# Reordering work in the two-layer encoder trunk: score groups of the mixer's first unit, norm helpers on the scalar engine, split order after the mixer, and the overlap at expert-job boundaries

A Trainium2 kernel in raw Bass, reviewed for correctness before it was run.

## The reference

~~~python
import jax, jax.numpy as jnp
from jax import lax
import numpy as np
D_MODEL = 1024
BATCH = 1
SEQ = 256
DEPTH = 2
D_MIX = D_MODEL
GLA_HEADS = 4
GLA_DV = D_MIX // 2 // GLA_HEADS
GLA_DK = GLA_DV // 2
GLA_RANK = 16
GLA_GATE_NORM = 16.0
HG_HEADS = 4
HG_DK = 128
HG_DV = D_MIX // 2 // HG_HEADS
CHUNK = 64
D_FF_DENSE = 2816
N_EXPERTS = 8
TOP_K = 2
D_FF_EXPERT = 3584
PLE_DIM = 256
EPS = 1e-6
HEAD_EPS = 1e-5
F_MIN = 1e-6
GLA_QK = GLA_HEADS * GLA_DK
GLA_V = GLA_HEADS * GLA_DV
HG_K = HG_HEADS * HG_DK
HG_V = HG_HEADS * HG_DV
IN_SPLIT_SIZES = (GLA_QK, GLA_QK, GLA_V, GLA_V, GLA_RANK, GLA_RANK,
                  HG_K, HG_K, HG_K, HG_V, HG_V)
D_IN_PROJ = sum(IN_SPLIT_SIZES)
kernel_name = "hybrid_gla_hgrn2_moe_bidir_encoder"
def rmsnorm(x, w, eps=EPS):
    xf = x.astype(jnp.float32)
    y = xf * lax.rsqrt(jnp.mean(xf * xf, axis=-1, keepdims=True) + eps)
    return (y * w.astype(jnp.float32)).astype(x.dtype)
def to_heads(a, n_heads):
    b, s, _ = a.shape
    return a.reshape(b, s, n_heads, -1).transpose(0, 2, 1, 3)
def chunk_gla(q, k, v, log_g):
    bn, h, t, dk = q.shape
    dv = v.shape[-1]
    n = t // CHUNK
    def to_chunks(a):
        return jnp.moveaxis(a.reshape(bn, h, n, CHUNK, a.shape[-1]), 2, 0)
    mask = jnp.tril(jnp.ones((CHUNK, CHUNK), dtype=bool))[:, :, None]
    mask_f = mask.astype(jnp.float32)
    def step(state, inp):
        q_c, k_c, v_c, g_c = inp
        b = jnp.cumsum(g_c, axis=-2)
        o_inter = jnp.einsum('bhck,bhkv->bhcv', q_c * jnp.exp(b), state)
        diff = b[:, :, :, None, :] - b[:, :, None, :, :]
        decay = jnp.exp(jnp.where(mask, diff, 0.0)) * mask_f
        scores = jnp.einsum('bhtsk,bhsk->bhts', q_c[:, :, :, None, :] * decay, k_c)
        o = o_inter + jnp.einsum('bhts,bhsv->bhtv', scores, v_c)
        b_last = b[:, :, -1:, :]
        state = (jnp.exp(b_last[:, :, 0, :])[..., None] * state
                 + jnp.einsum('bhsk,bhsv->bhkv', k_c * jnp.exp(b_last - b), v_c))
        return state, o
    s0 = jnp.zeros((bn, h, dk, dv), jnp.float32)
    _, o = lax.scan(step, s0, (to_chunks(q), to_chunks(k), to_chunks(v), to_chunks(log_g)))
    return jnp.moveaxis(o, 0, 2).reshape(bn, h, t, dv)
def bidir_gla(q, k_f, k_b, v, g_f, g_b):
    flip = lambda a: jnp.flip(a, axis=2)
    bsz = q.shape[0]
    o = chunk_gla(jnp.concatenate([q, flip(q)], 0),
                  jnp.concatenate([k_f, flip(k_b)], 0),
                  jnp.concatenate([v, flip(v)], 0),
                  jnp.concatenate([g_f, flip(g_b)], 0))
    return o[:bsz] + flip(o[bsz:])
def gated_head_norm(o, gate, w):
    o = o * lax.rsqrt(jnp.mean(o * o, axis=-1, keepdims=True) + HEAD_EPS) * w.astype(jnp.float32)
    b, h, s, dv = o.shape
    o = o.transpose(0, 2, 1, 3).reshape(b, s, h * dv)
    return o * jax.nn.silu(gate)
def hgrn_forget(z, lb):
    f = lb + (1.0 - lb) * jax.nn.sigmoid(z)
    log_f = jnp.log(jnp.maximum(f, F_MIN))
    k = (1.0 - lb) * jax.nn.sigmoid(-z)
    return log_f, k
def swiglu(v, wg, wu, wd):
    return (jax.nn.silu(v @ wg) * (v @ wu)) @ wd
def moe_swiglu(v, w_router, wg, wu, wd):
    logits = (v @ w_router).astype(jnp.float32)
    probs = jax.nn.softmax(logits, axis=-1)
    top_w, top_i = lax.top_k(probs, TOP_K)
    top_w = top_w / jnp.sum(top_w, axis=-1, keepdims=True)
    gates = jnp.sum(jax.nn.one_hot(top_i, N_EXPERTS, dtype=jnp.float32) * top_w[..., None], axis=-2)
    y = jnp.zeros(v.shape, jnp.float32)
    for e in range(N_EXPERTS):
        y = y + gates[..., e:e + 1] * swiglu(v, wg[e], wu[e], wd[e]).astype(jnp.float32)
    return y.astype(v.dtype)
def setup_inputs(seed: int = 0) -> dict:
    key = jax.random.key(seed)
    ks = jax.random.split(key, 24)
    f32 = jnp.float32
    def nrm(k, shape, fan_in):
        return jax.random.normal(k, shape, f32) * (fan_in ** -0.5)
    def gain(k, shape):
        return 1.0 + 0.05 * jax.random.normal(k, shape, f32)
    n_dense = (DEPTH + 1) // 2
    n_moe = DEPTH // 2
    return {
        "x": jax.random.normal(ks[0], (BATCH, SEQ, D_MODEL), f32),
        "p": jax.random.normal(ks[1], (DEPTH, BATCH, SEQ, PLE_DIM), f32),
        "w_in": nrm(ks[2], (DEPTH, D_MODEL, D_IN_PROJ), D_MODEL),
        "gla_wg2": nrm(ks[3], (DEPTH, 2, GLA_RANK, GLA_QK), GLA_RANK),
        "gla_bg": 0.1 * jax.random.normal(ks[4], (DEPTH, 2, GLA_QK), f32),
        "hg_lb_logits": jax.random.normal(ks[5], (DEPTH, 2, HG_K), f32),
        "gla_onorm": gain(ks[6], (DEPTH, GLA_DV)),
        "hg_onorm": gain(ks[7], (DEPTH, HG_DV)),
        "w_out": nrm(ks[8], (DEPTH, D_MIX, D_MODEL), D_MIX),
        "norm_mix": gain(ks[9], (DEPTH, D_MODEL)),
        "norm_ffn": gain(ks[10], (DEPTH, D_MODEL)),
        "w_dense_gate": nrm(ks[11], (n_dense, D_MODEL, D_FF_DENSE), D_MODEL),
        "w_dense_up": nrm(ks[12], (n_dense, D_MODEL, D_FF_DENSE), D_MODEL),
        "w_dense_down": nrm(ks[13], (n_dense, D_FF_DENSE, D_MODEL), D_FF_DENSE),
        "w_router": nrm(ks[14], (n_moe, D_MODEL, N_EXPERTS), D_MODEL),
        "w_exp_gate": nrm(ks[15], (n_moe, N_EXPERTS, D_MODEL, D_FF_EXPERT), D_MODEL),
        "w_exp_up": nrm(ks[16], (n_moe, N_EXPERTS, D_MODEL, D_FF_EXPERT), D_MODEL),
        "w_exp_down": nrm(ks[17], (n_moe, N_EXPERTS, D_FF_EXPERT, D_MODEL), D_FF_EXPERT),
        "w_ple_proj": nrm(ks[18], (DEPTH, PLE_DIM, D_MODEL), PLE_DIM),
        "w_ple_gate": nrm(ks[19], (DEPTH, D_MODEL, D_MODEL), D_MODEL),
        "norm_ple": gain(ks[20], (DEPTH, D_MODEL)),
        "norm_final": gain(ks[21], (D_MODEL,)),
    }
def reference(x, p, w_in, gla_wg2, gla_bg, hg_lb_logits, gla_onorm, hg_onorm, w_out,
              norm_mix, norm_ffn, w_dense_gate, w_dense_up, w_dense_down, w_router,
              w_exp_gate, w_exp_up, w_exp_down, w_ple_proj, w_ple_gate, norm_ple,
              norm_final):
    f32 = jnp.float32
    offsets = np.cumsum(IN_SPLIT_SIZES)[:-1].tolist()
    lb_p = jax.nn.softmax(hg_lb_logits.astype(f32), axis=0)
    lb_all = jnp.cumsum(lb_p, axis=0) - lb_p[0:1]
    h = x
    for i in range(DEPTH):
        u = rmsnorm(h, norm_mix[i])
        proj = (u @ w_in[i]).astype(f32)
        (gq, gk, gv, gr, glr_f, glr_b,
         hq, hf_f, hf_b, hv, hr) = jnp.split(proj, offsets, axis=-1)
        wg2 = gla_wg2[i].astype(f32)
        bg = gla_bg[i].astype(f32)
        g_f = jax.nn.log_sigmoid(glr_f @ wg2[0] + bg[0]) / GLA_GATE_NORM
        g_b = jax.nn.log_sigmoid(glr_b @ wg2[1] + bg[1]) / GLA_GATE_NORM
        k_gla = to_heads(gk, GLA_HEADS)
        o_gla = bidir_gla(to_heads(gq, GLA_HEADS) * (GLA_DK ** -0.5), k_gla, k_gla,
                          to_heads(gv, GLA_HEADS),
                          to_heads(g_f, GLA_HEADS), to_heads(g_b, GLA_HEADS))
        y_gla = gated_head_norm(o_gla, gr, gla_onorm[i])
        lb = lb_all[i]
        log_f_f, k_f = hgrn_forget(hf_f, lb[0])
        log_f_b, k_b = hgrn_forget(hf_b, lb[1])
        o_hg = bidir_gla(to_heads(jax.nn.silu(hq), HG_HEADS) * (HG_DK ** -0.5),
                         to_heads(k_f, HG_HEADS), to_heads(k_b, HG_HEADS),
                         to_heads(hv, HG_HEADS),
                         to_heads(log_f_f, HG_HEADS), to_heads(log_f_b, HG_HEADS))
        y_hg = gated_head_norm(o_hg, hr, hg_onorm[i])
        mixed = jnp.concatenate([y_gla, y_hg], axis=-1).astype(h.dtype) @ w_out[i]
        h = h + mixed
        v = rmsnorm(h, norm_ffn[i])
        j = i // 2
        if i % 2 == 0:
            ffn = swiglu(v, w_dense_gate[j], w_dense_up[j], w_dense_down[j])
        else:
            ffn = moe_swiglu(v, w_router[j], w_exp_gate[j], w_exp_up[j], w_exp_down[j])
        h = h + ffn
        gate = jax.nn.sigmoid(rmsnorm(h, norm_ple[i]) @ w_ple_gate[i])
        h = h + (p[i] @ w_ple_proj[i]) * gate
    return rmsnorm(h, norm_final)
_drawn_inputs = setup_inputs
def setup_inputs(seed=0):
    import zlib
    import numpy as np
    out = dict(_drawn_inputs(seed))
    spreads = {}
    factors = {}
    for name, (base, spread) in spreads.items():
        noise = np.random.default_rng([zlib.crc32(name.encode()), seed]).standard_normal(out[name].shape)
        drawn = base * np.exp(spread * noise) if base else spread * noise
        out[name] = __import__('jax').numpy.asarray(drawn.astype(out[name].dtype))
    for name, factor in factors.items():
        out[name] = (out[name] * factor).astype(out[name].dtype)
    return out
~~~

## The kernel before

This version passed the check below.

Parts that the change does not touch are left out, as marked.

~~~python
from contextlib import ExitStack
import concourse.bass as bass
import numpy as np
from concourse import mybir
F32 = mybir.dt.float32
BF16 = mybir.dt.bfloat16
F32R = mybir.dt.float32r
I32 = mybir.dt.int32
U32 = mybir.dt.uint32
ACT = mybir.ActivationFunctionType
ALU = mybir.AluOpType
P = 128
D = 1024
T = 256
NT = T // P
KD = D // P
DEPTH = 2
EPS, HEAD_EPS, F_MIN = 1e-6, 1e-5, 1e-6
LN_F_MIN = -13.815510557964274
CHUNK = 64
RANK = 16
FF_DENSE, FF_EXPERT, NE, PLE = 2816, 3584, 8, 256
CAP = 128
NJMAX = NE + 3
FG = 256
RING = 6
SLOT = 2048
SPLIT_RING = 3
SUB = 8
SUB_SCALE = 2.0 ** -14
LEVELS = (8, 16, 32)
SPLIT = dict(gq=0, gk=256, gv=512, gr=1024, glr=1536, hq=1568, hff=2080, hfb=2592, hv=3104, hr=3616)
PROJ = [("gr", 0, "tok", "a"), ("gr", 1, "tok", "a"), ("hr", 0, "tok", "a"), ("hr", 1, "tok", "a"),
# ... lines 34 to 37 left out
PROJ_BANK = {(s[0], s[1]): (4 + n) % 8 for n, s in enumerate(PROJ)}
C_MIX, C_FFN, C_PLE, C_BG, C_LB, C_GON, C_HON, NROW = 0, 16, 32, 48, 56, 72, 74, 76
O_MASK = 0
O_ID = O_MASK + 7 * P
O_IOTA = O_ID + P
O_TRI = O_IOTA + P
O_ONE = O_TRI + P
O_RST = O_ONE + P
NCONST = O_RST + T
HEADS = [[(u, 64 * hh, 64, 2 * u + hh) for hh in range(2)] for u in range(2)] + \
        [[(u, 0, P, 4 + u - 2)] for u in range(2, 6)]
PAIRS = [[(hd, t) for hd in heads for t in range(NT)] for heads in HEADS]
GROUPS_OF = [2 * len(p) for p in PAIRS]
NGROUP = sum(GROUPS_OF)
GROUP0 = [sum(GROUPS_OF[:u]) for u in range(6)]
def shape_constants(np):
    c = np.zeros((P, NCONST), np.float32)
    s, t = np.arange(P)[:, None], np.arange(P)[None, :]
    same = lambda n: (s // n) == (t // n)
    masks = [same(SUB) * (s <= t) / SUB_SCALE ** 2, same(SUB) * (s >= t) / SUB_SCALE ** 2]
    for m in LEVELS + (CHUNK,):
        masks.append(same(2 * m) * ((s // m) != (t // m)))
    for n, m in enumerate(masks + [np.ones((P, P))]):
        c[:, O_MASK + n * P:O_MASK + (n + 1) * P] = m
# ... lines 62 to 97 left out
HIGH_ORDER = [("normT", 0, 4), ("pT", 0, 1), ("pT", 1, 1), ("yT", 0, 4), ("normT", 1, 4), ("normT", 2, 4),
              ("normT", 3, 4), ("yT", 1, 4), ("normT", 4, 4), ("normT", 5, 4)]
HIGH_BEFORE = {x[:2]: sum(y[2] for y in HIGH_ORDER[:i]) for i, x in enumerate(HIGH_ORDER)}
FIRST_PART = [D // 2, 3 * FG, D // 2, 3 * FG, 3 * FG, D // 2, 3 * FG]
def trunk_kernel(nc, x, p, w_in, gla_wg2, gla_bg, hg_lb_logits, gla_onorm, hg_onorm, w_out, norm_mix,
# ... lines 103 to 105 left out
    with ctx:
        def sb(name, shape, dt=F32):
            return ctx.enter_context(nc.sbuf_tensor(name, shape, dt))
        def sem(name):
            return ctx.enter_context(nc.semaphore(name))
        def shared(*sets):
            places = []
            for tiles in sets:
                with ExitStack() as scope:
                    places.append([scope.enter_context(nc.sbuf_tensor(name, shape, dt)) for name, shape, dt in tiles])
            size = max(sum(4 * int(np.prod(shape[1:])) for _, shape, _ in tiles) for tiles in sets)
            ctx.enter_context(nc.sbuf_tensor("place_of_" + sets[0][0][0], [P, size // 4], F32))
# ... lines 118 to 132 left out
        NF = G[:, 0, 0:4, :].rearrange("p a b -> p (a b)")
        CST = sb("CST", [P, NCONST])
        RV = sb("RV", [NROW, P])
        RC = sb("RC", [P, NROW])
        LB = sb("LB", [P, 4, 8])
        LBX = sb("LBX", [P, 6, 8])
        TOT = sb("TOT", [P, 2, 6, 4])
        EF = sb("EF", [P, 2, 6, 4])
        WG2 = sb("WG2", [2 * RANK, DEPTH, 2, T])
        GLT = sb("GLT", [2 * RANK, T])
        PIN = sb("PIN", [P, DEPTH, NT, PLE])
        PH = sb("PH", [P, DEPTH, 2, T], F32R)
        PL = sb("PL", [P, DEPTH, 2, T], F32R)
        WR = sb("WR", [P, KD, NE])
        WRH = sb("WRH", [P, KD, NE], F32R)
        WRL = sb("WRL", [P, KD, NE], F32R)
        STAT = sb("STAT", [P, 5, 7, NT])
        SCALE = sb("SCALE", [P, NT, P])
        WARM = sb("WARM", [P, 2])
        HST = sb("HST", [P, 4, 16])
        ZB = sb("ZB", [1, 512], BF16)
        RT = sb("RT", [P, 24, 16])
        IDX = sb("IDX", [P, NT, 8], U32)
        JC = sb("JC", [P, NJMAX + 1, 4])
        JF = sb("JF", [P, 16])
        JT = sb("JT", [P, 16], I32)
        PLACE = sb("PLACE", [P, NT])
        GATE = sb("GATE", [P, NT])
        psum = [ctx.enter_context(nc.psum_tensor(f"bank{i}", [P, 512], F32)) for i in range(8)]
# ... lines 162 to 244 left out
        ND = FF_DENSE // FG
        NG = FF_EXPERT // FG
        assert ND % 2 == 1 and NG % 2 == 0 and (3 * NG) % RING == 0
        UNITS = []
# ... lines 249 to 257 left out
        UE = len(UNITS)
        TAIL = [("pp", 1)] + [("pg", 1, n) for n in range(4)]
        NSMALL = 9
# ... lines 261 to 266 left out
        def decayed(L, u):
            last = U0[("in", L, "hv", 1)]
            return X2[:, :, :, :] if u % 3 == 2 else X[:, (last - 2 + u % 3) % SPLIT_RING, :, :, :]
        def masked_scores(L, n):
            slot = U0[("in", L, "hv", 1)] % SPLIT_RING
            return X[:, slot, 0:4, :, :].rearrange("p a d t -> p a (d t)")[:, n % 4, :]
        def head_output(head, t):
            c = 2 * t + head % 2
            return psum[head // 2][:, c * P:(c + 1) * P]
# ... lines 276 to 280 left out
        def _(sp):
            sp.dma_start(h[:, :, :], x[0].rearrange("(t p) d -> p t d", p=P)).then_inc(x_in, 16)
            small = [
                (CST[:, O_ID:], consts[:, O_ID:]),
# ... lines 285 to 314 left out
            for n, u in enumerate(UNITS):
# ... lines 316 to 319 left out
                if n == RING - 1:
                    sp.dma_start(CST[:, 0:O_ID], consts[:, 0:O_ID]).then_inc(masks_in, 16)
                    sp.wait_ge(zeroed, 1)
                    for L in range(DEPTH):
# ... lines 324 to 375 left out
        def _(pe):
# ... lines 377 to 386 left out
            ALL = slice(None)
# ... lines 388 to 392 left out
            def turn_norm(r, first_bank, before=None):
                pe.wait_ge(scale_ready, r + 1)
                for b in range(4):
# ... lines 396 to 402 left out
                    last.then_inc(filled, 1)
            def columns(bank, w, count=2, arrival=None):
                for c in range(count):
                    for k in range(KD):
# ... lines 407 to 410 left out
                return last
            def tokens(bank, w, act, kt=KD, at=slice(0, FG), arrival=None):
                for t in range(NT):
                    for k in range(kt):
# ... lines 415 to 447 left out
            def scan(L):
                data(pe, ("hv", 0, L))
                data(pe, ("hv", 1, L))
                waiting = []
                def scores(g, ins):
                    n = L * NGROUP + g
                    if n >= 4:
                        pe.wait_ge(masked, n - 3)
                    c = 0
                    for keys, k_ap, q_ap in ins:
                        last = mm(psum[4 + n % 4][keys, c * P:(c + 1) * P], k_ap, q_ap, start=True, stop=True)
                        c += keys.stop == P
                    last.then_inc(score_full, 1)
                def weighted(g, sources, head, t, first, final):
                    n = L * NGROUP + g
                    if g % 2:
                        pe.wait_ge(masked, n + 1)
                    else:
                        pe.wait_ge(summed, n // 2 + 1)
                    o = head_output(head, t)
                    for c, s in enumerate(sources):
                        last = mm(o, masked_scores(L, n)[:, c * P:(c + 1) * P], V[:, s, head * P:(head + 1) * P],
                                  start=(first and c == 0), stop=(final and c == len(sources) - 1),
                                  skip_group_check=True)
                    last.then_inc(av_done, 1)
                g = 0
                for u in range(6):
                    xb, n = decayed(L, u), L * 6 + u
                    pe.wait_ge(diag_ready, 2 * n + 2)
                    pe.wait_ge(decayed_ready, 10 * n + 4)
                    for (_, p0, kd, head), t in PAIRS[u]:
                        dims, at = slice(p0, p0 + kd), slice(t * P, (t + 1) * P)
                        cross = 1 - t
                        half = [slice(t * P, t * P + CHUNK), slice(t * P + CHUNK, (t + 1) * P)]
                        whole = slice(0, P)
                        groups = [[(whole, xb[dims, 1, d, at], xb[dims, 0, d, at]) for d in range(2)] +
                                  [(whole, xb[dims, s, 0, at], xb[dims, s, 1, at]) for s in (2, 3)],
                                  [(whole, xb[dims, 4, 0, at], xb[dims, 4, 1, at])] +
                                  [(slice(d * CHUNK, (d + 1) * CHUNK), xb[dims, 6, d, half[d]], xb[dims, 5, d, at])
                                   for d in range(2)] +
                                  [(whole, xb[dims, 7, cross, 0:P], xb[dims, 7, cross, P:2 * P])]]
                        for i, ins in enumerate(groups):
                            if i == 1:
                                pe.wait_ge(decayed_ready, 10 * n + 10)
                            scores(g, ins)
                            waiting.append((g, [[t, t], [t, t, 1 - t]][i], head, t, i == 0, i == 1))
                            g += 1
                            if len(waiting) > 2:
                                weighted(*waiting.pop(0))
                for w in waiting:
                    weighted(*w)
            def mix_out(L):
                for b in range(4):
                    pe.wait_ge(y_ready, 3 * L + max(b, 1))
                    transposes(psum[4 + b], lambda kk, t: hn[:, t, (2 * b + kk) * P:(2 * b + kk + 1) * P])
                for n in range(4):
                    tokens(psum[n], cols(split(U0[("out", L, n)])), (XH, XL),
                           arrival=("yT", L) if n == 0 else None).then_inc(filled, 1)
            def dense():
                for n in range(4):
# ... lines 508 to 511 left out
                def gate_up(half, n, further, free, arrival=None):
                    for c in range(2):
                        if free is not None:
                            pe.wait_ge((silu_ready, hs_ready)[c], free)
                        columns(psum[4 + c + 2 * half], cols(split(n + c, further)),
                                arrival=arrival if c == 0 else None).then_inc(gu_full[c], 1)
                def down(half, n, further, ready, final=False):
                    pe.wait_ge(hidden_ready, ready)
                    w = rows(split(n, further))
# ... lines 521 to 538 left out
            def route():
# ... lines 540 to 558 left out
                mm(bank[:, 16:24], ones, m[:, 0:8], start=True, stop=False)
                mm(bank[:, 16:24], ones, m[:, 8:16], start=False, stop=True).then_inc(filled, 1)
            def gather(j):
                pe.wait_ge(hn_ready, 2)
                pe.wait_ge(pick_ready, 2 * j + 2)
                for k in range(KD):
                    for t in range(NT):
                        for part in (NH, NL):
                            last = mm(psum[2 + k // 4][:, (k % 4) * P:(k % 4 + 1) * P],
                                      part[:, t, k * P:(k + 1) * P], PICK[:, t, :],
                                      start=(t == 0 and part is NH), stop=(t == NT - 1 and part is NL))
                    if k % 4 == 3:
                        last.then_inc(gather_full, 1)
            def job(j):
                base = NG * j
                further = 3 * NG * j
                pe.wait_ge(gathered, 2 * j + 2)
                for t in range(NT):
                    last = nc.tensor.transpose(psum[2][:, t * P:(t + 1) * P], PICK[:, t, :].bitcast(F32), ident)
                last.then_inc(pickT_full, 1)
                def gate_or_up(f, half, which, n, on, wait):
                    if wait:
                        pe.wait_ge((e_silu, e_hid)[which], base + f - 1)
                    w = cols(split(n, on))
                    for k in range(KD):
                        last = three(psum[4 + 2 * half + which][:, 0:FG], parts((VH, VL), ALL, k), parts(w, ALL, k),
                                     k == 0, k == KD - 1)
                    last.then_inc((e_gate, e_up)[which], 1)
                def turn(f, half, wait):
                    pe.wait_ge(e_hid, base + f + 1)
                    if wait:
                        pe.wait_ge(e_ht, base + f - 1)
                    for k in range(2):
                        last = nc.tensor.transpose(psum[2 + half][:, k * P:(k + 1) * P],
                                                   HS[:, half, k * P:(k + 1) * P], ident)
                    last.then_inc(e_ht_full, 1)
                def down(f, half, n, on, first=False, final=False):
                    pe.wait_ge(e_ht, base + f + 1)
                    w = rows(split(n, on))
# ... lines 598 to 600 left out
                                         parts(w, ALL, k, slice(c * 512, (c + 1) * 512)),
                                         first and k == 0, final and k == 1)
                    last.then_inc(e_down, 1)
                def step(f, half, n, on, wait, turn_wait=True, first=False):
                    gate_or_up(f, half, 0, n, on, wait)
                    turn(f - 1, 1 - half, turn_wait)
                    gate_or_up(f, half, 1, n + 1, on, wait)
                    down(f - 1, 1 - half, n + 2, on, first)
                pe.wait_ge(scat_done, 4 * j + 1)
                gate_or_up(0, 0, 0, UE, further, False)
                pe.wait_ge(scat_done, 4 * j + 2)
                gate_or_up(0, 0, 1, UE + 1, further, False)
                pe.wait_ge(scat_done, 4 * j + 4)
                pe.wait_ge(pickT_ready, j + 1)
                step(1, 1, UE + 2, further, False, turn_wait=False, first=True)
                step(2, 0, UE + 5, further, True, turn_wait=False)
                with pe.Fori(1, NG // 2 - 1) as i:
                    step(2 * i + 1, 1, UE + 2, further + RING * i, True)
                    step(2 * i + 2, 0, UE + 5, further + RING * i, True)
# ... lines 620 to 627 left out
                for t in range(NT):
                    for c in range(2):
                        bank, place = psum[4 + 2 * t + c][:, :], PICKT[:, t * P:(t + 1) * P]
                        mm(bank, place, YH[:, c * 512:(c + 1) * 512], start=True, stop=False)
                        mm(bank, place, YL[:, c * 512:(c + 1) * 512], start=False, stop=True).then_inc(scat_full, 1)
            def ple(L, base, further, jobs=0):
                first = 0 if L else 4
                if L:
                    pe.wait_ge(gathered, 2 * jobs + 2)
                w = rows(split(base, further))
                for n in range(4):
# ... lines 639 to 665 left out
        def _(act):
# ... lines 667 to 676 left out
            def scaled_high(name, first_bank, column):
                for b in range(4):
                    bank = take(name + (b,), first_bank + b)
                    for c in range(2):
                        col = column(2 * b + c)
                        last = fn(XH[:, 2 * b + c, :], bank[:, c * T:(c + 1) * T], ACT.Copy, scale=RC[:, col:col + 1])
                    last.then_inc(xh_ready, 1)
            def squares_of(r, part):
                c = (0, FIRST_PART[r], D)[part:part + 2]
                for t in range(NT):
                    fn(hn[:, t, c[0]:c[1]], h[:, t, c[0]:c[1]], ACT.Square,
                       accum_out=STAT[:, part, r, t:t + 1]).then_inc(squares, 1)
            def norm_first(r):
                if r == 0:
                    act.wait_ge(x_in, 16)
                else:
                    act.wait_ge(h_first, r)
                squares_of(r, 0)
            def norm_last(r):
                fn(WARM[:, 1:2], WARM[:, 0:1], ACT.Sqrt)
                if r:
                    act.wait_ge(h_ready, r)
                squares_of(r, 1)
                act.wait_ge(mean_ready, r + 1)
                fn(STAT[:, 4, r, :], STAT[:, 3, r, :], ACT.Sqrt).then_inc(root_ready, 1)
            def head_squares(L, bank, unit):
                act.wait_ge(av_done, L * NGROUP + GROUP0[unit] + GROUPS_OF[unit])
                for head in (2 * bank, 2 * bank + 1):
                    for t in range(NT):
                        n = 4 * bank + 2 * t + head % 2
                        fn(hn[:, t, head * P:(head + 1) * P], head_output(head, t), ACT.Square,
                           accum_out=HST[:, 0, n:n + 1]).then_inc(osq, 1)
            def mixer(L):
                last_unit = U0[("in", L, "hv", 1)]
# ... lines 711 to 759 left out
                act.wait_ge(omean, 2 * L + 1)
                fn(HST[:, 2, 0:12], HST[:, 1, 0:12], ACT.Sqrt).then_inc(oroot, 1)
                act.wait_ge(score_full, L * NGROUP + GROUP0[4])
                high(last_unit + 1)
                act.wait_ge(score_full, L * NGROUP + GROUP0[5])
                high(last_unit + 2)
                head_squares(L, 3, 5)
                act.wait_ge(omean, 2 * L + 2)
                fn(HST[:, 2, 12:16], HST[:, 1, 12:16], ACT.Sqrt).then_inc(oroot, 1)
                scaled_high(("yT", L), 4, lambda k: (C_GON if k < 4 else C_HON) + L)
                high(last_unit + 3)
# ... lines 771 to 775 left out
            def dense():
                first = U0[("dg", 0)]
                def step(f, half, turns, wait):
                    n = first + 3 * (f if isinstance(f, int) else 2 - half) + 2
                    act.wait_ge(gu_full[0], f + 1)
                    if wait:
                        act.wait_ge(hs_ready, f - 1)
                    fn(SG[:, half, :], psum[4 + 2 * half][:, :], ACT.Silu).then_inc(silu_ready, 1)
# ... lines 784 to 789 left out
                    act.wait_ge(hs_ready, f + 1)
                    if wait:
                        act.wait_ge(down_done, f - 1)
                    fn(HH[:, half, :], HS[:, half, :], ACT.Copy).then_inc(hh_ready, 1)
# ... lines 794 to 814 left out
            def job(j):
                base, jt = NG * j, 3 * NG // RING * j
                def silu(f, half, wait):
                    act.wait_ge(e_gate, base + f + 1)
                    if wait:
                        act.wait_ge(e_hid, base + f - 1)
                    fn(SG[:, half, 0:FG], psum[4 + 2 * half][:, 0:FG], ACT.Silu).then_inc(e_silu, 1)
                def turned(f, half, wait):
                    act.wait_ge(e_ht_full, base + f + 1)
                    if wait:
                        act.wait_ge(e_down, base + f - 1)
                    fn(HH[:, half, 0:FG], psum[2 + half][:, 0:FG], ACT.Copy).then_inc(e_hh, 1)
                def step(f, half, n, turns, wait, turned_wait):
                    silu(f, half, wait)
                    turned(f - 1, 1 - half, turned_wait)
                    high(UE + n, turns)
                    act.wait_ge(e_up, base + f + 1)
                    high(UE + n + 1, turns)
                    act.wait_ge(e_down, base + f)
                    high(UE + n + 2, turns)
                act.wait_ge(pickT_full, j + 1)
                fn(PICKT[:, :], psum[2][:, 0:T], ACT.Copy).then_inc(pickT_ready, 1)
                silu(0, 0, False)
# ... lines 838 to 863 left out
                    if n == 3:
                        norm_first(3 * L + 3)
                    bank = take(("pg", L, n), (4 if L else 0) + n)
                    if n >= 2:
                        data(act, ("pp", L, n - 2))
                    fn(SG[:, n % 2, :], bank[:, :], ACT.Sigmoid).then_inc(emptied["a"], 1)
                    if n < (1 if L else 3):
                        high(base + SPLIT_RING + 1 + n, turns)
            act.wait_ge(zeroed, 1)
            norm_first(0)
            norm_last(0)
            high(0)
            data(act, "rows")
            for L in range(DEPTH):
                if L:
                    norm_last(3 * L)
                    follow(("pg", 0, 3))
                scaled_high(("normT", 3 * L), 0, lambda k: C_MIX + KD * L + k)
                if L == 0:
                    for layer in range(DEPTH):
# ... lines 884 to 895 left out
                else:
                    act.wait_ge(filled, number["logitsT"][0])
                    for t in range(NT):
                        fn(NH[:, t, :], h[:, t, :], ACT.Copy, scale=STAT[:, 2, 4, t:t + 1]).then_inc(nh_ready, 1)
                    act.wait_ge(rt_shift, 1)
                    for t in range(NT):
                        fn(RT[:, 2, t * 8:(t + 1) * 8], RT[:, 1, t * 8:(t + 1) * 8], ACT.Exp,
                           accum_out=RT[:, 3, t:t + 1]).then_inc(rt_exp, 1)
                    gather_high(0)
                    act.wait_ge(table_ready, 1)
                    nj = NE + nc.scalar.value_load(JT[0:1, 15:16], min_val=0, max_val=NJMAX - NE)
                    with act.Fori(0, nj) as j:
                        job(j)
                    further = 3 * NG // RING * nj
                if L:
                    norm_first(5)
                    norm_last(5)
                ple(L, U0[("pp", 0)] if L == 0 else UE, further)
            norm_last(6)
        @block.gpsimd
        def _(pool):
            for L in range(DEPTH):
                for u in range(6):
                    n, xb = L * 6 + u, decayed(L, u)
                    def times(dst, src, other, ready):
                        pool.wait_ge(exp_ready, 10 * n + ready)
                        nc.gpsimd.tensor_tensor(dst, src, other, ALU.mult).then_inc(decayed_ready, 1)
                    for i, m in enumerate(LEVELS):
                        v = both_ways(xb, (2 + i) * 2 * T, m, 0)
# ... lines 925 to 929 left out
                    pool.wait_ge(edge_ready, 4 * L + 4)
                    pool.wait_ge(decayed_ready, 10 * n + 8)
                    o5, o6, o7 = (a * 2 * T for a in (5, 6, 7))
                    ef = u * 4
# ... lines 934 to 940 left out
        def _(dve):
            tt, ts, stt = nc.vector.tensor_tensor, nc.vector.tensor_scalar, nc.vector.scalar_tensor_tensor
            steps = [0]
            def link(ins):
                steps[0] += 1
                ins.then_inc(dve_step, 1)
                dve.wait_ge(dve_step, steps[0])
            def take(name, bank):
                dve.wait_ge(filled, number[name][0])
                return psum[bank]
            def low(n, further=0):
                dve.wait_ge(high_ready, n + 1 + further)
                s = n % SPLIT_RING
                tt(W[:, s, 1, :], ring[:, n % RING, :], W[:, s, 0, :].bitcast(F32), ALU.subtract).then_inc(split_ready, 1)
            def reciprocal_root(r):
                dve.wait_ge(squares, 4 * r + 4)
                link(tt(STAT[:, 2, r, :], STAT[:, 0, r, :], STAT[:, 1, r, :], ALU.add))
                ts(STAT[:, 3, r, :], STAT[:, 2, r, :], 1.0 / D, EPS, ALU.mult, ALU.add).then_inc(mean_ready, 1)
                dve.wait_ge(root_ready, r + 1)
                link(nc.vector.reciprocal(STAT[:, 2, r, :], STAT[:, 4, r, :]))
                if r < 6:
# ... lines 962 to 974 left out
            data(dve, "rows")
            def scaled_low(name, first_bank, column):
                for b in range(4):
                    dve.wait_ge(xh_ready, HIGH_BEFORE[name] + b + 1)
# ... lines 979 to 1000 left out
            def mixer(L):
# ... lines 1002 to 1010 left out
                def difference(u, part):
                    n, xb = L * 6 + u, decayed(L, u)
                    if part == 0:
                        if u >= 3:
                            dve.wait_ge(score_full, L * NGROUP + GROUP0[u - 2])
                        elif u < 2:
                            used(dve, ("in", L, *(("gv", 1), ("hv", 0))[u]))
# ... lines 1018 to 1101 left out
                        for t in range(NT):
                            n, c = 4 * bank + 2 * t + head % 2, head * P
                            last = stt(hn[:, t, c:c + P], head_output(head, t), HST[:, 3, n:n + 1],
                                       SR[:, t, c:c + P], ALU.mult, ALU.mult)
                    return last
                def mask(g):
                    n = L * NGROUP + g
                    if g == 0:
                        dve.wait_ge(masks_in, 16)
                    w = 384 if g % 2 else 512
                    dve.wait_ge(score_full, n + 1)
                    if n >= 4:
                        dve.wait_ge(av_done, n - 3)
                    tt(masked_scores(L, n)[:, 0:w], psum[4 + n % 4][:, 0:w], CST[:, O_MASK + (g % 2) * 512:][:, 0:w],
                       ALU.mult).then_inc(masked, 1)
                def add_up(g):
                    n = L * NGROUP + g
                    dve.wait_ge(masked, n + 1)
                    a = masked_scores(L, n)
                    tt(a[:, 0:256], a[:, 0:256], a[:, 256:512], ALU.add).then_inc(summed, 1)
                for u in range(6):
                    for g in range(GROUPS_OF[u]):
                        mask(GROUP0[u] + g)
                        if g % 2:
                            add_up(GROUP0[u] + g - 1)
                        if g == 1 and u < 5:
                            diagonal(u + 1)
                        if g < 4 and u < 4:
                            difference(u + 2, g)
                        if u == 5 and g == 2:
                            head_means(0, 12)
                dve.wait_ge(oroot, 2 * L + 1)
                link(nc.vector.reciprocal(HST[:, 3, 0:12], HST[:, 2, 0:12]))
                gated(0)
                gated(1).then_inc(y_ready, 1)
                gated(2).then_inc(y_ready, 1)
                head_means(12, 16)
                low(last_unit + 1)
                dve.wait_ge(oroot, 2 * L + 2)
                link(nc.vector.reciprocal(HST[:, 3, 12:16], HST[:, 2, 12:16]))
                gated(3).then_inc(y_ready, 1)
                low(last_unit + 2)
                scaled_low(("yT", L), 4, lambda k: (C_GON if k < 4 else C_HON) + L)
                low(last_unit + 3)
                for n in range(4):
                    two = take(("mix", L, n), n)[:, :].rearrange("p (a n) -> p a n", a=2)
                    hv = h[:, :, n * FG:(n + 1) * FG]
                    tt(hv, two, hv, ALU.add).then_inc(emptied["v"], 1)
                    if n > 1:
                        data(dve, ("mix", L, n))
                        nc.vector.memset(LBX[:, 0, 0:1], 0.0).then_inc((h_first, h_ready)[n - 2], 1)
                    if n < 3:
                        low(U0[("out", L, n)] + SPLIT_RING)
                reciprocal_root(3 * L + 1)
                low(U0[("out", L, 3)] + SPLIT_RING)
            def dense():
# ... lines 1158 to 1180 left out
                for c in range(2):
                    for t in range(NT):
                        hv = h[:, t, c * 512:(c + 1) * 512]
                        last = tt(hv, psum[2 * t + c][:, :], hv, ALU.add)
                    last.then_inc((h_first, h_ready)[c], 1)
                reciprocal_root(2)
                low(first + 3 * ND + 2)
            def route():
# ... lines 1189 to 1208 left out
                gates, picks = RT[:, 13, :], RT[:, 8, :]
                tt(picks, RT[:, 9, :], RT[:, 10, :], ALU.add).then_inc(rt_mask, 1)
                first, second = both(6, 1), both(6, 2)[:, :, 1:2]
                link(tt(RT[:, 3, 4:6].unsqueeze(2), first, second, ALU.add))
# ... lines 1213 to 1231 left out
            def further_jobs():
# ... lines 1233 to 1239 left out
                for e in range(NJMAX - NE):
# ... lines 1241 to 1247 left out
                    link(ts(JC[:, NE + e, 0:2], RT[:, 22, 0:2], -float(CAP), None, ALU.add))
                nc.vector.memset(LBX[:, 0, 0:1], 0.0).then_inc(scat_done, 4)
                nc.vector.tensor_copy(JT[:, :], JF[:, :]).then_inc(table_ready, 1)
                dve.wait_ge(table_ready, 1)
            def picks(j):
                nc.vector.tensor_copy(PLACE[:, :], JC[:, bass.ds(j, 1), 0:NT].rearrange("p a c -> p (a c)"))\
                    .then_inc(place_ready, 1)
# ... lines 1255 to 1257 left out
            def gather_low(j):
                for b in range(2):
                    dve.wait_ge(vh_ready, 2 * j + b + 1)
                    for k in range(4 * b, 4 * b + 4):
                        c = C_FFN + KD + k
                        last = stt(VL[:, k, :], psum[2 + b][:, (k % 4) * P:(k % 4 + 1) * P], RC[:, c:c + 1],
                                   VH[:, k, :].bitcast(F32), ALU.mult, ALU.subtract)
                    last.then_inc(gathered, 1)
            def job(j):
                base, further = NG * j, 3 * NG * j
                dve.wait_ge(scat_done, 4 * j + 4)
                nc.vector.tensor_copy(GATE[:, :], JC[:, bass.ds(j, 1), NT:2 * NT].rearrange("p a c -> p (a c)"))\
                    .then_inc(gate_ready, 1)
                def hidden(f, half, wait):
                    dve.wait_ge(e_silu, base + f + 1)
                    dve.wait_ge(e_up, base + f + 1)
                    if wait:
                        dve.wait_ge(e_ht_full, base + f - 1)
                    tt(HS[:, half, 0:FG], psum[5 + 2 * half][:, 0:FG], SG[:, half, 0:FG], ALU.mult).then_inc(e_hid, 1)
                def turned(f, half):
                    dve.wait_ge(e_hh, base + f + 1)
                    tt(HL[:, half, 0:FG], psum[2 + half][:, 0:FG], HH[:, half, 0:FG].bitcast(F32),
                       ALU.subtract).then_inc(e_ht, 1)
                def step(f, half, n, on, wait):
                    turned(f - 1, 1 - half)
                    low(UE + n, on)
                    hidden(f, half, wait)
                    low(UE + n + 1, on)
                    low(UE + n + 2, on)
                low(UE + 3, further)
                hidden(0, 0, False)
                low(UE + 4, further)
                step(1, 1, 5, further, False)
                step(2, 0, 8, further, True)
                with dve.Fori(1, NG // 2 - 1) as i:
                    step(2 * i + 1, 1, 5, further + RING * i, True)
                    step(2 * i + 2, 0, 8, further + RING * i, True)
                turned(NG - 2, 0)
                low(UE + 3 * NG - 1, further)
                hidden(NG - 1, 1, True)
                low(UE + 3 * NG, further)
                turned(NG - 1, 1)
                picks(j + 1)
                low(UE + 3 * NG + 1, further)
                for c in range(2):
                    cols_ = slice(c * 512, (c + 1) * 512)
                    dve.wait_ge(yh_ready, 2 * j + c + 1)
                    last = tt(YL[:, cols_], psum[c][:, :], YH[:, cols_].bitcast(F32), ALU.subtract)
                last.then_inc(ys_ready, 1)
                gather_low(j + 1)
                dve.wait_ge(gate_ready, j + 1)
                for t in range(NT):
                    for c in range(2):
                        dve.wait_ge(scat_full, 4 * j + 2 * t + c + 1)
                        hv = h[:, t, c * 512:(c + 1) * 512]
                        stt(hv, psum[4 + 2 * t + c][:, :], GATE[:, t:t + 1], hv,
                            ALU.mult, ALU.add).then_inc(scat_done, 1)
                low(UE + 3 * NG + 2, further)
            def ple(L, base, further):
                low(base + SPLIT_RING, further)
                scaled_low(("normT", 3 * L + 2), 4 if L else 0, lambda k: C_PLE + KD * L + k)
                for n in range(4):
# ... lines 1320 to 1325 left out
                    if n > 1:
                        last.then_inc((h_first, h_ready)[n - 2], 1)
                    if n < (1 if L else 3):
                        low(base + SPLIT_RING + 1 + n, further)
            for L in range(DEPTH):
# ... lines 1331 to 1348 left out
                else:
# ... lines 1350 to 1354 left out
                    with dve.Fori(0, nj) as j:
                        job(j)
                    dve.wait_ge(scat_done, 4 * nj + 4)
                    nc.vector.memset(LBX[:, 0, 0:1], 0.0).then_inc(h_first, 1)
                    nc.vector.memset(LBX[:, 0, 1:2], 0.0).then_inc(h_ready, 1)
                    reciprocal_root(5)
                    ple(1, UE, 3 * NG * nj)
            reciprocal_root(6)
            dve.wait_ge(last_in, 16)
            for t in range(NT):
                stt(hn[:, t, :], h[:, t, :], STAT[:, 2, 6, t:t + 1], NF[:, :], ALU.mult, ALU.mult).then_inc(out_ready, 1)
_INS = ["x", "p", "w_in", "gla_wg2", "gla_bg", "hg_lb_logits", "gla_onorm", "hg_onorm", "w_out", "norm_mix",
        "norm_ffn", "w_dense_gate", "w_dense_up", "w_dense_down", "w_router", "w_exp_gate", "w_exp_up",
        "w_exp_down", "w_ple_proj", "w_ple_gate", "norm_ple", "norm_final"]
_OUTS = [((1, T, D), "float32")]
def kernel(**inputs):
# ... lines 1371 to 1376 left out
    for name in _INS + ["consts"]:
        a = shape_constants(_np) if name == "consts" else _np.ascontiguousarray(inputs[name])
        arrays[f"in_{name}_dram"] = a
        args.append(nc.dram_tensor(f"in_{name}_dram", a.shape, _mybir.dt.from_np(a.dtype), kind="ExternalInput").ap())
    for i, (shape, dtype) in enumerate(_OUTS):
        dt = _mybir.dt.from_np(_np.dtype(dtype))
        args.append(nc.dram_tensor(f"out_{i}_dram", shape, dt, kind="ExternalOutput").ap())
# ... lines 1384 to 1388 left out
~~~

## The change

The change removes stalls at phase boundaries. In the first mixer unit all four early score groups run before the four late ones, so TensorE need not wait at once for the last decayed operands; tables `SCORES`, `PART_OF` and `SUMS` replace the parity arithmetic. In the expert jobs, TensorE starts on the first half of the gathered activations while the second half is still being split, and the next job's pick matrix is built earlier. Norms 0 and 5 become one `norm_whole` call, and VectorE delivers the mixer output before the low parts of the next weights.

~~~diff
--- before.py
+++ after.py
@@ -46,10 +46,14 @@
 NCONST = O_RST + T
 HEADS = [[(u, 64 * hh, 64, 2 * u + hh) for hh in range(2)] for u in range(2)] + \
         [[(u, 0, P, 4 + u - 2)] for u in range(2, 6)]
 PAIRS = [[(hd, t) for hd in heads for t in range(NT)] for heads in HEADS]
-GROUPS_OF = [2 * len(p) for p in PAIRS]
+SCORES = [[(hd, t, i) for i in range(2) for hd, t in PAIRS[0]]] + \
+         [[(hd, t, i) for hd, t in p for i in range(2)] for p in PAIRS[1:]]
+GROUPS_OF = [len(p) for p in SCORES]
 NGROUP = sum(GROUPS_OF)
+PART_OF = [i for unit in SCORES for _, _, i in unit]
+SUMS = [PART_OF[:g + 1].count(0) for g in range(NGROUP)]
 GROUP0 = [sum(GROUPS_OF[:u]) for u in range(6)]
 def shape_constants(np):
     c = np.zeros((P, NCONST), np.float32)
     s, t = np.arange(P)[:, None], np.arange(P)[None, :]
@@ -457,26 +461,27 @@
                     for keys, k_ap, q_ap in ins:
                         last = mm(psum[4 + n % 4][keys, c * P:(c + 1) * P], k_ap, q_ap, start=True, stop=True)
                         c += keys.stop == P
                     last.then_inc(score_full, 1)
-                def weighted(g, sources, head, t, first, final):
+                def weighted(g, part, head, t):
                     n = L * NGROUP + g
-                    if g % 2:
+                    if part:
                         pe.wait_ge(masked, n + 1)
                     else:
-                        pe.wait_ge(summed, n // 2 + 1)
+                        pe.wait_ge(summed, L * SUMS[-1] + SUMS[g])
+                    sources = [[t, t], [t, t, 1 - t]][part]
                     o = head_output(head, t)
                     for c, s in enumerate(sources):
                         last = mm(o, masked_scores(L, n)[:, c * P:(c + 1) * P], V[:, s, head * P:(head + 1) * P],
-                                  start=(first and c == 0), stop=(final and c == len(sources) - 1),
+                                  start=(part == 0 and c == 0), stop=(part == 1 and c == 2),
                                   skip_group_check=True)
                     last.then_inc(av_done, 1)
                 g = 0
                 for u in range(6):
                     xb, n = decayed(L, u), L * 6 + u
                     pe.wait_ge(diag_ready, 2 * n + 2)
                     pe.wait_ge(decayed_ready, 10 * n + 4)
-                    for (_, p0, kd, head), t in PAIRS[u]:
+                    for (_, p0, kd, head), t, i in SCORES[u]:
                         dims, at = slice(p0, p0 + kd), slice(t * P, (t + 1) * P)
                         cross = 1 - t
                         half = [slice(t * P, t * P + CHUNK), slice(t * P + CHUNK, (t + 1) * P)]
                         whole = slice(0, P)
@@ -485,16 +490,15 @@
                                   [(whole, xb[dims, 4, 0, at], xb[dims, 4, 1, at])] +
                                   [(slice(d * CHUNK, (d + 1) * CHUNK), xb[dims, 6, d, half[d]], xb[dims, 5, d, at])
                                    for d in range(2)] +
                                   [(whole, xb[dims, 7, cross, 0:P], xb[dims, 7, cross, P:2 * P])]]
-                        for i, ins in enumerate(groups):
-                            if i == 1:
-                                pe.wait_ge(decayed_ready, 10 * n + 10)
-                            scores(g, ins)
-                            waiting.append((g, [[t, t], [t, t, 1 - t]][i], head, t, i == 0, i == 1))
-                            g += 1
-                            if len(waiting) > 2:
-                                weighted(*waiting.pop(0))
+                        if i == 1:
+                            pe.wait_ge(decayed_ready, 10 * n + 10)
+                        scores(g, groups[i])
+                        waiting.append((g, i, head, t))
+                        g += 1
+                        if len(waiting) > 2:
+                            weighted(*waiting.pop(0))
                 for w in waiting:
                     weighted(*w)
             def mix_out(L):
                 for b in range(4):
@@ -571,17 +575,19 @@
                         last.then_inc(gather_full, 1)
             def job(j):
                 base = NG * j
                 further = 3 * NG * j
-                pe.wait_ge(gathered, 2 * j + 2)
+                pe.wait_ge(gathered, 2 * j + 1)
                 for t in range(NT):
                     last = nc.tensor.transpose(psum[2][:, t * P:(t + 1) * P], PICK[:, t, :].bitcast(F32), ident)
                 last.then_inc(pickT_full, 1)
-                def gate_or_up(f, half, which, n, on, wait):
+                def gate_or_up(f, half, which, n, on, wait, gathering=False):
                     if wait:
                         pe.wait_ge((e_silu, e_hid)[which], base + f - 1)
                     w = cols(split(n, on))
                     for k in range(KD):
+                        if gathering and k == KD // 2:
+                            pe.wait_ge(gathered, 2 * j + 2)
                         last = three(psum[4 + 2 * half + which][:, 0:FG], parts((VH, VL), ALL, k), parts(w, ALL, k),
                                      k == 0, k == KD - 1)
                     last.then_inc((e_gate, e_up)[which], 1)
                 def turn(f, half, wait):
@@ -606,9 +612,9 @@
                     turn(f - 1, 1 - half, turn_wait)
                     gate_or_up(f, half, 1, n + 1, on, wait)
                     down(f - 1, 1 - half, n + 2, on, first)
                 pe.wait_ge(scat_done, 4 * j + 1)
-                gate_or_up(0, 0, 0, UE, further, False)
+                gate_or_up(0, 0, 0, UE, further, False, gathering=True)
                 pe.wait_ge(scat_done, 4 * j + 2)
                 gate_or_up(0, 0, 1, UE + 1, further, False)
                 pe.wait_ge(scat_done, 4 * j + 4)
                 pe.wait_ge(pickT_ready, j + 1)
@@ -685,21 +691,25 @@
                 c = (0, FIRST_PART[r], D)[part:part + 2]
                 for t in range(NT):
                     fn(hn[:, t, c[0]:c[1]], h[:, t, c[0]:c[1]], ACT.Square,
                        accum_out=STAT[:, part, r, t:t + 1]).then_inc(squares, 1)
+            def root(r):
+                act.wait_ge(mean_ready, r + 1)
+                fn(STAT[:, 4, r, :], STAT[:, 3, r, :], ACT.Sqrt).then_inc(root_ready, 1)
             def norm_first(r):
-                if r == 0:
-                    act.wait_ge(x_in, 16)
-                else:
-                    act.wait_ge(h_first, r)
+                act.wait_ge(h_first, r)
                 squares_of(r, 0)
             def norm_last(r):
                 fn(WARM[:, 1:2], WARM[:, 0:1], ACT.Sqrt)
-                if r:
-                    act.wait_ge(h_ready, r)
+                act.wait_ge(h_ready, r)
                 squares_of(r, 1)
-                act.wait_ge(mean_ready, r + 1)
-                fn(STAT[:, 4, r, :], STAT[:, 3, r, :], ACT.Sqrt).then_inc(root_ready, 1)
+                root(r)
+            def norm_whole(r, semaphore, value):
+                fn(WARM[:, 1:2], WARM[:, 0:1], ACT.Sqrt)
+                act.wait_ge(semaphore, value)
+                squares_of(r, 0)
+                squares_of(r, 1)
+                root(r)
             def head_squares(L, bank, unit):
                 act.wait_ge(av_done, L * NGROUP + GROUP0[unit] + GROUPS_OF[unit])
                 for head in (2 * bank, 2 * bank + 1):
                     for t in range(NT):
@@ -869,10 +879,9 @@
                     fn(SG[:, n % 2, :], bank[:, :], ACT.Sigmoid).then_inc(emptied["a"], 1)
                     if n < (1 if L else 3):
                         high(base + SPLIT_RING + 1 + n, turns)
             act.wait_ge(zeroed, 1)
-            norm_first(0)
-            norm_last(0)
+            norm_whole(0, x_in, 16)
             high(0)
             data(act, "rows")
             for L in range(DEPTH):
                 if L:
@@ -907,10 +916,9 @@
                     with act.Fori(0, nj) as j:
                         job(j)
                     further = 3 * NG // RING * nj
                 if L:
-                    norm_first(5)
-                    norm_last(5)
+                    norm_whole(5, scat_done, 4 * nj + 4)
                 ple(L, U0[("pp", 0)] if L == 0 else UE, further)
             norm_last(6)
         @block.gpsimd
         def _(pool):
@@ -1107,13 +1115,13 @@
                 def mask(g):
                     n = L * NGROUP + g
                     if g == 0:
                         dve.wait_ge(masks_in, 16)
-                    w = 384 if g % 2 else 512
+                    w = 384 if PART_OF[g] else 512
                     dve.wait_ge(score_full, n + 1)
                     if n >= 4:
                         dve.wait_ge(av_done, n - 3)
-                    tt(masked_scores(L, n)[:, 0:w], psum[4 + n % 4][:, 0:w], CST[:, O_MASK + (g % 2) * 512:][:, 0:w],
+                    tt(masked_scores(L, n)[:, 0:w], psum[4 + n % 4][:, 0:w], CST[:, O_MASK + PART_OF[g] * 512:][:, 0:w],
                        ALU.mult).then_inc(masked, 1)
                 def add_up(g):
                     n = L * NGROUP + g
                     dve.wait_ge(masked, n + 1)
@@ -1121,9 +1129,9 @@
                     tt(a[:, 0:256], a[:, 0:256], a[:, 256:512], ALU.add).then_inc(summed, 1)
                 for u in range(6):
                     for g in range(GROUPS_OF[u]):
                         mask(GROUP0[u] + g)
-                        if g % 2:
+                        if g and PART_OF[GROUP0[u] + g - 1] == 0:
                             add_up(GROUP0[u] + g - 1)
                         if g == 1 and u < 5:
                             diagonal(u + 1)
                         if g < 4 and u < 4:
@@ -1135,14 +1143,14 @@
                 gated(0)
                 gated(1).then_inc(y_ready, 1)
                 gated(2).then_inc(y_ready, 1)
                 head_means(12, 16)
-                low(last_unit + 1)
                 dve.wait_ge(oroot, 2 * L + 2)
                 link(nc.vector.reciprocal(HST[:, 3, 12:16], HST[:, 2, 12:16]))
                 gated(3).then_inc(y_ready, 1)
+                low(last_unit + 1)
+                scaled_low(("yT", L), 4, lambda k: (C_GON if k < 4 else C_HON) + L)
                 low(last_unit + 2)
-                scaled_low(("yT", L), 4, lambda k: (C_GON if k < 4 else C_HON) + L)
                 low(last_unit + 3)
                 for n in range(4):
                     two = take(("mix", L, n), n)[:, :].rearrange("p (a n) -> p a n", a=2)
                     hv = h[:, :, n * FG:(n + 1) * FG]
@@ -1291,14 +1299,15 @@
                 step(2, 0, 8, further, True)
                 with dve.Fori(1, NG // 2 - 1) as i:
                     step(2 * i + 1, 1, 5, further + RING * i, True)
                     step(2 * i + 2, 0, 8, further + RING * i, True)
+                dve.wait_ge(pickT_full, j + 1)
+                picks(j + 1)
                 turned(NG - 2, 0)
                 low(UE + 3 * NG - 1, further)
                 hidden(NG - 1, 1, True)
+                turned(NG - 1, 1)
                 low(UE + 3 * NG, further)
-                turned(NG - 1, 1)
-                picks(j + 1)
                 low(UE + 3 * NG + 1, further)
                 for c in range(2):
                     cols_ = slice(c * 512, (c + 1) * 512)
                     dve.wait_ge(yh_ready, 2 * j + c + 1)
~~~

## The check

The check is the build for the chip, then a run in the instruction-level simulator with its race detector on. The run must end, and the outputs must be finite and agree with the reference within bounds. The ways it can end:

A. it passes
B. a data race: two accesses to the same memory (SBUF, PSUM or DRAM) that nothing orders, a PSUM bank conflict among them
C. a semaphore race: a wait that different increments can meet, or an increment or clear that is not ordered with a wait and can change what the wait sees
D. deadlock or hang: instructions wait on each other for ever, whether the build finds the cycle, the simulator stops, or the run times out
E. NaN or inf turns up in an output or on the way
F. wrong values: finite, but they differ from the reference by more than the check allows
G. a read of memory that was never written or still holds another tile's data, or an access out of bounds
H. the build refuses the kernel: no space, an operand or instruction that the hardware rules do not allow, or a check of the builder such as low-precision accumulation
I. the chip stops the program with an error

## The review, before the run

**Score order and PSUM accumulation (least trust).** `PAIRS[0]` is (head 0, t 0), (head 0, t 1), (head 1, t 0), (head 1, t 1). `SCORES[0]` now runs part 0 of all four as g = 0..3, then part 1 as g = 4..7.

`weighted` follows that order through the `waiting` queue. It writes `psum[head // 2][:, c * P:(c + 1) * P]` with `c = 2 * t + head % 2`, so all four outputs are 128-column blocks of the same bank, `psum[0]`, on all partitions.

Each part 0 begins with `start=(part == 0 and c == 0)`, and part 1 has no start. The Trainium skill, "PSUM — Partial Sum Buffer", says that a first matmul clears the written bits of the whole 2 KiB bank in the quadrants it writes. A later matmul without the flag overwrites where the bit is clear.

- g=0 writes block 0 and sets its bits.
- g=1 (block 2), g=2 (block 1) and g=3 (block 3) each clear the whole bank's bits. After g=3 only block 3 has bits set.
- g=4, part 1 of (head 0, t 0), finds block 0 clear. Its first matmul overwrites the part-0 sum, and the next two add to that.
- g=5 and g=6 lose blocks 2 and 1 in the same way. Only g=7 adds correctly.

Before, each pair's two parts were adjacent, so the next start came after the previous sum was complete. Units 1 to 5 keep that order and stay right.

The lost part holds the diagonal and levels 8 and 16, which are all contributions within a 32-token block. This hits three of four (head, tile) outputs of GLA heads 0 and 1, in both layers. The values stay finite because part 1 is written in full. The head norm and `w_out` carry the error into `h` and the router. `skip_group_check=True` turns off a check that might have objected.

**Counts in the scan.** `GROUPS_OF` is [8, 8, 4, 4, 4, 4], `NGROUP` 32, `SUMS[-1]` 16. VectorE runs `add_up` for 0, 1, 2, 3 after masks 1, 2, 3, 4, then 8, 10, and so on, giving 16 per layer. Every unit ends with part 1, so none is missed. `weighted(3)` needs `summed` 4, after mask 4. That needs score 4 and `av_done` 1, both earlier on TensorE. No cycle.

**Masks and score slots.** The width and offset use `PART_OF[g]` and match the 512 or 384 columns written. Slot reuse is still held by `masked` n-3 and `av_done` n-3.

**`gathered` at 2j+1.** The transposes write only `psum[2]`, which `gather_low` b=0 has finished reading. `psum[3]` is another bank. `gate_or_up` uses k 0..3 first and waits for 2j+2 at k = 4, before `VH`/`VL` blocks 4..7. Safe.

**Early `picks(j + 1)`.** `PICK` is last read in job j by the two transposes, covered by `dve.wait_ge(pickT_full, j + 1)`. The next gather writes `psum[2]` and `psum[3]`. `down(NG - 1)` already waits for the final `e_ht`; the order of gather after it lies in omitted lines, a small residual risk.

**`turned(NG - 1, 1)` before `low(UE + 3 * NG)`.** TensorE needs only splits up to UE+3NG-1 before that turn and final down. Those lows come first, and the lows still run in ascending order. No cycle visible.

**`norm_whole`.** `squares` still gets four increments per norm. For norm 5, `scat_done` starts at 4 and gains 4 per job, so 4*nj+4 means every `h` update has finished. VectorE still raises `h_first` and `h_ready`, so norm 6 counts correctly.

**Mixer tail.** The lows stay last_unit+1, +2, +3. ScalarE's highs +1 and +2 precede `scaled_high`, and +3 follows it, so VectorE's new order waits on nothing behind it.

No new tile, operand form or dtype appears.

Chances: A 9%, B 2%, C 1%, D 3%, E 1%, F 81%, G 1%, H 1%, I 1%.

Forecast: F.

## The result

The version gave wrong values.

~~~text
output 0 (1, 256, 1024): relative error 3.287e-01 (under 2e-2 is asked for); farthest at (0, 18, 99): 1.7251853942871094 for -0.3529496490955353
~~~

## The repair

A later version passed the same check. Against the failing version:

~~~diff
--- before.py
+++ after.py
@@ -41,20 +41,19 @@
 O_ID = O_MASK + 7 * P
 O_IOTA = O_ID + P
 O_TRI = O_IOTA + P
 O_ONE = O_TRI + P
 O_RST = O_ONE + P
 NCONST = O_RST + T
 HEADS = [[(u, 64 * hh, 64, 2 * u + hh) for hh in range(2)] for u in range(2)] + \
         [[(u, 0, P, 4 + u - 2)] for u in range(2, 6)]
 PAIRS = [[(hd, t) for hd in heads for t in range(NT)] for heads in HEADS]
-SCORES = [[(hd, t, i) for i in range(2) for hd, t in PAIRS[0]]] + \
-         [[(hd, t, i) for hd, t in p for i in range(2)] for p in PAIRS[1:]]
+SCORES = [[(hd, t, i) for hd, t in p for i in range(2)] for p in PAIRS]
 GROUPS_OF = [len(p) for p in SCORES]
 NGROUP = sum(GROUPS_OF)
 PART_OF = [i for unit in SCORES for _, _, i in unit]
 SUMS = [PART_OF[:g + 1].count(0) for g in range(NGROUP)]
 GROUP0 = [sum(GROUPS_OF[:u]) for u in range(6)]
 def shape_constants(np):
     c = np.zeros((P, NCONST), np.float32)
     s, t = np.arange(P)[:, None], np.arange(P)[None, :]
     same = lambda n: (s // n) == (t // n)
~~~

## Why

**The fault.** In the failing version the first unit's groups are listed part by part: `SCORES = [[(hd, t, i) for i in range(2) for hd, t in PAIRS[0]]]`. With `PAIRS[0]` this gives part 0 of (head 0, t 0), (head 0, t 1), (head 1, t 0) and (head 1, t 1) as g = 0 to 3, then part 1 in the same order as g = 4 to 7. The `waiting` queue hands them to `weighted` in that order.

All four outputs lie in one PSUM bank. `head_output` returns `psum[head // 2]` with `c = 2 * t + head % 2`, so the four groups use column blocks 0, 2, 1 and 3 of `psum[0]`, each on all 128 partitions.

Each part 0 opens with `start=(part == 0 and c == 0)`. Part 1 has no start and relies on adding to what part 0 left. By the skill page "PSUM — Partial Sum Buffer", a starting matmul clears the written bits of the whole bank in the quadrants it writes and leaves the data. A later matmul without the flag overwrites where the bit is clear.

The events, in TensorE's order:

1. g = 0 writes block 0 and sets its bits.
2. g = 1, 2 and 3 start in blocks 2, 1 and 3, and each clears the bits of the whole bank. After g = 3 only block 3 has bits set.
3. g = 4 is part 1 of block 0. Its first matmul overwrites the part-0 sum, and its other two add to that.
4. g = 5 and g = 6 do the same to blocks 2 and 1. Only g = 7 adds to its part 0.

Three of the four outputs of GLA heads 0 and 1 lose part 0 in each layer. By the masks, that part holds the diagonal 8-token blocks and levels 8 and 16, which is every contribution within a 32-token block. The result stays finite, all matmuls are ordered on one engine, and the run ends. Only the comparison objects: a relative error of 3.287e-01 where under 2e-2 is asked for.

**The repair.** It changes one statement. `SCORES` becomes `[[(hd, t, i) for hd, t in p for i in range(2)] for p in PAIRS]`, so part 1 of a pair follows its part 0 directly. The next start in `psum[0]` then comes after the earlier sum is complete, and clearing bits without touching data does no harm. This cures the fault; no check was loosened.

`PART_OF` and `SUMS` follow from `SCORES`. With the repaired order they reduce to the old parity and to the old `n // 2 + 1` counts. All the other edits remain in the version that passed: the earlier `gathered` wait, the moved `picks(j + 1)`, `norm_whole`, and the reordered `low` calls. With the pair order restored they pass together, so they do not make the check fail by themselves.

A repair that keeps the new order could set the start flag only on the first matmul that each layer's scan issues in each output bank. The other groups would find their bits clear and overwrite, since their columns are disjoint. Not run.

**Not settled.** No intermediate values are printed, so the loss of part 0 follows from code and rule and was not observed directly. The repair alone would not tell it from a count or mask error peculiar to the part-by-part order; the counts and masks work out correctly by hand. How much of the error comes from the heads and how much from routing changed downstream is not shown.

## On a chip

Yes, it would give silently wrong numbers on a chip. The skill page on PSUM reports measurements on trn2 in which a second starting matmul in the same bank and quadrant made the first group's next matmul overwrite its partial sum, with no error raised; this kernel itself was not run on a chip here.

## The review in hindsight

The review was right in letter and cause. The deciding step was to map the four outputs to addresses: it worked out from `c = 2 * t + head % 2` that they are "128-column blocks of the same bank, `psum[0]`". It then followed the written bits group by group in the new order. Disjoint columns look independent until the start flag's reach over the whole bank is applied.

It also noted why the old order was safe with the same flags, namely that "the next start came after the previous sum was complete". The repair restores exactly this.

The places it closed as safe, such as the `gathered` wait at 2j+1, the early `picks(j + 1)`, `norm_whole` and the mixer tail, all remain in the version that passed. The small risk it left on the early `picks(j + 1)` did not materialise in that run. Its remark that `skip_group_check=True` turns off a check that "might have objected" was rightly left open, for nothing shown says whether that check would have caught this.

## What to carry to other kernels

When a change reorders accumulating matmuls, list for every PSUM bank the starts and the later additions in their new issue order. A start in one column block clears the written bits of the whole bank in the quadrants it writes, so a group left open in another block on those quadrants loses its partial sum at its next matmul without a start. Correct semaphore counts and a clean race detector say nothing about this, because all the matmuls are already ordered on one engine. Check that each group is finished before the next start in its bank and quadrants. Where several groups stay open together, check that the one start is on the first matmul issued there, that it covers every quadrant the groups write, and that their columns are disjoint.
